# A change to a kernel

A Trainium2 kernel in Tile. Each change is traced through the code before it is run; then its result is given, and at the end why.

## The inputs

From the reference program:

~~~python
D_MODEL = 1024
BATCH = 1
SEQ = 1024
DEPTH = 2
DEC_BATCH = 1
DEC_SEQ = 1024
PAST_LEN = 128
HEAD_DIM = 64
A_HEADS = 8
B_HEADS = 8
B_KV_HEADS = 2
A_WIDTH = A_HEADS * HEAD_DIM
B_WIDTH = B_HEADS * HEAD_DIM
B_KV_WIDTH = B_KV_HEADS * HEAD_DIM
MIX_WIDTH = A_WIDTH + B_WIDTH
ATTN_IN = 3 * A_WIDTH + B_WIDTH + 2 * B_KV_WIDTH + MIX_WIDTH
DILATED_PATTERNS = ((128, 1), (512, 4), (2048, 16))
ROPE_THETA = 500000.0
ROPE_DIM = HEAD_DIM // 4
AXIAL_THETA = 10000.0
GRID_W = 64
Q_BLOCK = 128
POOL_WINDOWS = (2, 4, 8, 16)
POOL_GROUPS = 4
POOL_WIDTH = D_MODEL
POOL_GROUP_DIM = POOL_WIDTH // POOL_GROUPS
NORM_EPS = 1e-6
NEG_INF = -1e30
kernel_name = 'hybrid_dilated_axial_pool_encoder'
_drawn_inputs = setup_inputs
def setup_inputs(seed: int = 0) -> dict:
    key = jax.random.key(seed)
    ks = jax.random.split(key, 20)
    n_attn = (DEPTH + 1) // 2
    n_pool = DEPTH // 2
    f32 = jnp.float32
    nrm = lambda k, shp: jax.random.normal(k, shp, f32)
    return {
        'x_prompt': nrm(ks[0], (BATCH, SEQ, D_MODEL)),
        'x_sample': nrm(ks[1], (DEC_BATCH, DEC_SEQ, D_MODEL)),
        'c_prompt': nrm(ks[2], (BATCH, D_MODEL)),
        'c_sample': nrm(ks[3], (DEC_BATCH, D_MODEL)),
        'ada_w': nrm(ks[4], (DEPTH, D_MODEL, 3 * D_MODEL)) * (0.3 * D_MODEL ** -0.5),
        'ada_b': nrm(ks[5], (DEPTH, 3 * D_MODEL)) * 0.01,
        'pre_norm': 1.0 + 0.05 * nrm(ks[6], (DEPTH, D_MODEL)),
        'post_norm': 1.0 + 0.05 * nrm(ks[7], (DEPTH, D_MODEL)),
        'attn_w_in': nrm(ks[8], (n_attn, D_MODEL, ATTN_IN)) * D_MODEL ** -0.5,
        'attn_q_norm': 1.0 + 0.05 * nrm(ks[9], (n_attn, HEAD_DIM)),
        'attn_k_norm': 1.0 + 0.05 * nrm(ks[10], (n_attn, HEAD_DIM)),
        'attn_w_out': nrm(ks[11], (n_attn, MIX_WIDTH, D_MODEL)) * MIX_WIDTH ** -0.5,
        'pool_w_in': nrm(ks[12], (n_pool, D_MODEL, 2 * POOL_WIDTH)) * D_MODEL ** -0.5,
        'pool_w_grp': nrm(ks[13], (n_pool, POOL_GROUPS, POOL_GROUP_DIM, POOL_GROUP_DIM)) * POOL_GROUP_DIM ** -0.5,
        'pool_scale': 1.0 + 0.1 * nrm(ks[14], (n_pool, POOL_WIDTH)),
        'pool_w_out': nrm(ks[15], (n_pool, POOL_WIDTH, D_MODEL)) * POOL_WIDTH ** -0.5,
    }
def setup_inputs(seed=0):
    import zlib
    import numpy as np
    out = dict(_drawn_inputs(seed))
    spreads = {}
    factors = {'ada_b': 3.244,
     'pre_norm': 3.012,
     'post_norm': 4.116,
     'attn_q_norm': 8.0,
     'attn_k_norm': 8.0,
     'pool_scale': 3.119}
    for name, (base, spread) in spreads.items():
        noise = np.random.default_rng([zlib.crc32(name.encode()), seed]).standard_normal(out[name].shape)
        drawn = base * np.exp(spread * noise) if base else spread * noise
        out[name] = __import__('jax').numpy.asarray(drawn.astype(out[name].dtype))
    for name, factor in factors.items():
        out[name] = (out[name] * factor).astype(out[name].dtype)
    return out
~~~

## The kernel

This version passes the check below. Parts that the changes do not touch are left out, as marked.

~~~python
from contextlib import ExitStack
import concourse.bass as bass
from concourse import mybir
from concourse.masks import make_identity
F32 = mybir.dt.float32
F32R = mybir.dt.float32r
AF = mybir.ActivationFunctionType
ALU = mybir.AluOpType
AX = mybir.AxisListType.X
PSUM = bass.MemoryType.PSUM
P = 128
D = 1024
KT = 8
S = 1024
NT = 8
HD = 64
EPS = 1e-6
# ... lines 18 to 24 stand in the diff
    def tile(self, shape, dt, name, tag=None, bufs=None):
        for tags, p in self.pools:
            if tags is None or tag in tags:
                return p.tile(shape, dt, name=name, tag=tag, bufs=bufs) if tag else p.tile(shape, dt, name=name)
class Halves:
    def __init__(self, trunk, pool, lazy=False):
        self.make = lambda: [pool.tile([P, KT // 2, 2, S], F32R, name=trunk.n("hT"), tag="hT", bufs=2) for _ in range(2)]
        self.tiles = None if lazy else self.make()
    def __getitem__(self, at):
        self.tiles = self.tiles or self.make()
# ... lines 35 to 41 left out
class Trunk:
    def __init__(self, ctx, tc, t):
        self.ctx, self.tc, self.t = ctx, tc, t
        self.nc = tc.nc
        nc = self.nc
        self.base = ctx.enter_context(tc.tile_pool(name="base", bufs=1))
        self.psT = ctx.enter_context(tc.tile_pool(name="psT", bufs=3, space=PSUM))
        self.xi = {}
# ... lines 50 to 55 stand in the diff
        b = self.base
        self.identr = b.tile([P, P], F32R, name="identr")
        self.ident = self.identr.bitcast(F32)
        with tc.tile_pool(name="idt", bufs=1) as tp:
            idt = tp.tile([P, P], F32, name="idt")
            make_identity(nc, idt)
# ... lines 62 to 65 left out
        self.psum("A", "S")
        self.psum("B", "S")
        self.mod_d = self.dram.tile([2, 2, 3, D], F32, name="mod_d")
        self.x1_d = self.dram.tile([2, S, D], F32, name="x1_d")
        self.y_d = self.dram.tile([2, D, S], F32, name="y_d")
        self.hs_d = self.dram.tile([NT, 2, P, 4, P], F32, name="hs_d")
        self.v_d = [self.dram.tile([4, 288, P], F32, name=f"v_d{i}") for i in range(3)]
    def n(self, s):
        self.uid += 1
        return f"{s}_{self.uid}"
# ... lines 76 to 78 left out
    def psum(self, half, kind):
        if half in self.psX:
            self.psX[half][1].__exit__(None, None, None)
            del self.psX[half]
        if kind:
            c = self.tc.tile_pool(name=self.n("ps" + half), bufs=1, space=PSUM, reuse_waits="tile",
                                  side="left" if half == "A" else "right")
            self.psX[half] = (kind, c, c.__enter__())
    def ptile(self, kind):
        if kind == "J" and self.psX["B"][0] == "S":
            kind = "T"
        if kind in "TO":
            return (self.psO if kind == "O" else self.psT).tile([P, 512], F32, name=self.n(kind), tag=kind)
        pools = [p for k, c, p in self.psX.values() for _ in range(k.count(kind))]
        n = self.xi[kind] = self.xi.get(kind, 0) + 1
        pool = pools[n % len(pools)]
        return pool.tile([P, 1024 if kind == "S" else 512], F32, name=self.n(kind), tag=kind, bufs=pools.count(pool))
# ... lines 96 to 118 left out
    def ada_rows(self, l, c, o, W, ps, row, bias, f):
        nc, t = self.nc, self.t
        sl = slice(o, o + W)
        nc.sync.dma_start(bias, t["ada_b"][l : l + 1, D * c + o : D * c + o + W].to_broadcast([2, W]))
        if c > 0:
            nc.sync.dma_start(f, t["pre" if c == 1 else "post"][l : l + 1, sl].to_broadcast([2, W]))
# ... lines 125 to 132 left out
        self.dq.dma_start(self.mod_d[l, :, c, sl], row)
        yield
    def ada_src(self, l, c, i):
        o = D * c + 256 * i
        return self.t["ada_w"][l].rearrange("(k p) c -> p k c", p=P)[:, :, o : o + 256]
    def ada_first(self, ap, stage):
        nc, t = self.nc, self.t
        W = 512
# ... lines 141 to 146 stand in the diff
            for k in range(KT):
# ... lines 148 to 155 stand in the diff
                    for i in range(2):
                        nc.tensor.matmul(ps[c][0:34, W * i : W * i + W], self.cz[:, k, :], w[:, W * i : W * i + W],
                                         start=(k + e == 0), stop=(k + e == KT))
                if c == 1:
                    yield
            sb = ap.tile([34, D], F32, name=self.n("sb"), tag="v", bufs=2)
            nc.scalar.activation(sb[:, 0:W], ps[c][0:34, 0:W], AF.Copy)
            nc.vector.tensor_copy(sb[:, W:], ps[c][0:34, W:])
            T = self.ptile("T")[:, 0 : 34 * KT].rearrange("p (k e) -> p k e", e=34)
            for k in range(KT):
                nc.tensor.transpose(T[:, k, :], sb[:, k * P : (k + 1) * P], self.ident[0:34, 0:34])
            Tv = T.rearrange("p k e -> p e k")
            cv = col[:, :, c, :]
            nc.vector.tensor_tensor(cv, Tv[:, 0:2], cst[:, c : c + 1, :].to_broadcast([P, 2, KT]), ALU.add)
            nc.vector.tensor_tensor(cv, Tv[:, 32:34], cv, ALU.add)
            if c == 1:
                nc.vector.scalar_tensor_tensor(cv, cv, 1.0, cst[:, 2:3, :].to_broadcast([P, 2, KT]), op0=ALU.add,
                                               op1=ALU.mult)
    def mod_rows(self, ap):
        nc = self.nc
        T = self.ptile("T")
        nc.tensor.transpose(T[0:16, 0:P], self.col[:, 1].rearrange("p c k -> p (c k)"), self.ident)
        rows = ap.tile([16, P], F32, name="mrow0", tag="r2", bufs=2)
        nc.scalar.activation(rows, T[0:16, 0:P], AF.Copy)
        nc.sync.dma_start(self.mod_d[0, 1, 0:2].rearrange("c (k p) -> (c k) p", p=P), rows)
    def ada_rest(self, ap):
# ... lines 182 to 184 left out
        def step(load):
            if cur:
# ... lines 187 to 192 left out
                next(gen)
            if load and todo:
                l, c, i = todo.pop(0)
                w = self.load_block(ap, self.ada_src(l, c, i), step=False)
# ... lines 197 to 199 left out
                next(gen)
                cur.append((w, ps, gen))
        return step
    def mrow(self, pool, l, s, c, tag):
        r = pool.tile([P, D], F32, name=self.n("row"), tag=tag, bufs=1)
        self.nc.sync.dma_start(r, self.mod_d[l, s, c : c + 1, :].to_broadcast([P, D]))
        return r
    def h_tile(self, pool, x, g, sh, idm, put, junk=None, eng=None):
        nc = self.nc
        ss = pool.tile([P, 1], F32, name=self.n("ss"), tag="ss", bufs=6)
        if junk is None:
            junk = pool.tile([P, D], F32, name=self.n("jk"), tag="jk", bufs=2)
        nc.scalar.activation(junk, x, AF.Square, accum_out=ss)
        r = self.rstd(pool, ss, D, 1)
        nc.vector.scalar_tensor_tensor(x, x, r, g, op0=ALU.mult, op1=ALU.mult)
        (eng or nc.gpsimd).tensor_tensor(x, x, sh, ALU.add)
        for b in range(2):
# ... lines 217 to 223 stand in the diff
            if lo is not None:
                nc.vector.tensor_tensor(lo, Tv, hi.bitcast(F32), ALU.subtract)
            if done:
                done()
            yield
# ... lines 229 to 234 left out
    def put_stash(self, pool, i):
        def put(b):
            hl = pool.tile([P, 4, P], F32, name=self.n("hl"), tag="hl", bufs=2)
            return hl, None, lambda: self.nc.sync.dma_start(self.hs_d[i, b], hl)
        return put
    def split(self, hi, lo, src, dve_lo=False, act=False):
        nc = self.nc
        if act:
            nc.scalar.activation(hi, src, AF.Copy)
# ... lines 244 to 250 stand in the diff
            self.wi = wi
        w = (self.base if wi % 2 else wp).tile([P, 2, KT, 256], F32R, name=self.n("w"), tag="w", bufs=1)
# ... lines 253 to 265 stand in the diff
        return self.load_block(wp, src, z=2)
    def consts_B(self, ap, bp):
        nc, t = self.nc, self.t
# ... lines 269 to 279 stand in the diff
                tb = ap.tile([P, 2, NT, HD], F32, name=self.n("tb"), tag="P", bufs=TUNE["P"])
            gl = g[:, None, 0:32].to_broadcast([P, NT, 32])
            gh = g[:, None, 32:64].to_broadcast([P, NT, 32])
            nc.vector.tensor_tensor(tb[:, 0, :, 0:32], cs[:, 0], gl, ALU.mult)
            nc.vector.tensor_tensor(tb[:, 0, :, 32:64], cs[:, 0], gh, ALU.mult)
            nc.vector.scalar_tensor_tensor(tb[:, 1, :, 0:32], cs[:, 1], -1.0, gh, op0=ALU.mult, op1=ALU.mult)
            nc.vector.tensor_tensor(tb[:, 1, :, 32:64], cs[:, 1], gl, ALU.mult)
            self.ropB[nm] = tb
# ... lines 288 to 293 left out
        self.maskb = cp.tile([P, 4, 128], F32, name=self.n("maskb"), tag="maskb")
        nc.sync.dma_start(self.maskb, t["k_maskb"])
    def proj_tile(self, ps, hT, w, tt):
        nc = self.nc
        for k in range(KT):
            hi = hT[:, k, 0, tt * P : (tt + 1) * P]
# ... lines 300 to 308 stand in the diff
        nc.vector.scalar_tensor_tensor(out, out, 1.0, src, op0=ALU.add, op1=ALU.mult)
    def evac_J(self, ap, ps):
        x = ap.tile([P, 2, 256], F32, name=self.n("xj"), tag="r1", bufs=TUNE["r1"])
        self.nc.scalar.activation(x, ps, AF.Copy)
        return x
    def put_T(self, rows, dsts):
        nc = self.nc
        T = self.ptile("T")
        Tr = T.bitcast(F32R)
        for i, r in enumerate(rows):
            nc.tensor.transpose(Tr[:, i * P : (i + 1) * P], r, self.identr)
        for f in dsts:
            f(T)
    def dup(self, dst, at, view):
        def f(T):
            src = view(T)[at : at + HD]
            self.nc.scalar.activation(dst[0:HD], src, AF.Copy)
            if TUNE["dv"]:
                self.nc.vector.tensor_copy(dst[HD:P], src)
            else:
                self.nc.scalar.activation(dst[HD:P], src, AF.Copy)
        return f
    def unit_A(self, ap, subs, hT, j, out):
        nc = self.nc
        w = self.load_block(ap, self.t["win"][j])
        yield
        cp = subs["A"]
        st = {}
        st["q"] = ap.tile([P, S], F32R, name=self.n("qT"), tag="qT", bufs=4)
        st["qb"] = ap.tile([P, S], F32R, name=self.n("qT"), tag="qT", bufs=4)
        for nm in ("kh", "kl"):
            k = st[nm] = ap.tile([P, 4, 288], F32R, name=self.n(nm), tag="kk", bufs=4)
# ... lines 341 to 349 left out
        def trans(hf):
            hl = hls[2 * hf : 2 * hf + 2]
            sl = slice(hf * 512, hf * 512 + 512)
            def rows(c):
                return [hl[i // 2][:, i % 2, c].rearrange("p a d -> p (a d)") for i in range(4)]
            qb = st["qb"].rearrange("p (t r m) -> p r t m", t=8, r=4)[:, 2 * hf : 2 * hf + 2]
            self.put_T(rows(0), [
                lambda T: nc.scalar.activation(st["q"][:, sl], T, AF.Copy, scale=0.125),
                lambda T: nc.scalar.activation(qb, T.rearrange("p (r t m) -> p r t m", r=2, t=8), AF.Copy,
                                               scale=0.125)])
            self.put_T(rows(1), [self.dup(st[nm][:, 2 * hf : 2 * hf + 2, 16:272], HD * e,
                                          lambda T: T.rearrange("p (r u) -> p r u", r=2))
                                 for e, nm in enumerate(("kh", "kl"))])
        for pr in range(4):
# ... lines 364 to 371 left out
            ra = ap.tile([P, 2, 2, 16], F32, name=self.n("ra"), tag="r2", bufs=2)
            rb = ap.tile([P, 2, 2, 16], F32, name=self.n("rb"), tag="r2", bufs=2)
            tb = [self.ropA[:, i, 2 * pr : 2 * pr + 2, None, :] for i in range(2)]
            re = nc.gpsimd if TUNE["rp"] else nc.vector
            re.tensor_tensor(ra, qk[:, :, :, 0:16], tb[0].to_broadcast([P, 2, 2, 16]), ALU.mult)
            re.tensor_tensor(rb[:, :, :, 0:8], qk[:, :, :, 8:16], tb[1][:, :, :, 0:8].to_broadcast([P, 2, 2, 8]), ALU.mult)
            re.tensor_tensor(rb[:, :, :, 8:16], qk[:, :, :, 0:8], tb[1][:, :, :, 8:16].to_broadcast([P, 2, 2, 8]), ALU.mult)
            re.tensor_tensor(qk[:, :, :, 0:16], ra, rb, ALU.add)
            hl = ap.tile([P, 2, 2, 2, HD], F32R, name=self.n("hl"), tag="rhl", bufs=2)
            nc.vector.tensor_copy(hl[:, :, :, 0, :], qk)
            nc.gpsimd.tensor_tensor(hl[:, :, :, 1, :], qk, hl[:, :, :, 0, :].bitcast(F32), ALU.subtract)
            hls.append(hl)
# ... lines 384 to 394 left out
    def b_norm(self, ap, bp, x, tb, pr, fast=False):
        nc = self.nc
        sq = bp.tile([P, 2, 2, HD], F32, name=self.n("sq"), tag="r2", bufs=2)
        if fast:
# ... lines 399 to 404 left out
        nc.vector.tensor_tensor(x, x, r[:, :, :, None].to_broadcast([P, 2, 2, HD]), ALU.mult)
        b = bp.tile([P, 2, 2, HD], F32, name=self.n("bb"), tag="r2", bufs=2)
        sl = slice(2 * pr, 2 * pr + 2)
        def tv(c, lo, n):
            return tb[:, c, sl, None, lo : lo + n].to_broadcast([P, 2, 2, n])
        nc.gpsimd.tensor_tensor(b[:, :, :, 0:32], x[:, :, :, 32:64], tv(1, 0, 32), ALU.mult)
        nc.gpsimd.tensor_tensor(b[:, :, :, 32:64], x[:, :, :, 0:32], tv(1, 32, 32), ALU.mult)
        (nc.vector if fast or TUNE["bx"] < 1 else nc.gpsimd).tensor_tensor(x, x, tv(0, 0, HD), ALU.mult)
        (nc.vector if fast or TUNE["bx"] < 2 else nc.gpsimd).tensor_tensor(x, x, b, ALU.add)
        return x
    def unit_KV(self, ap, subs, hT, out):
        nc = self.nc
        w = self.kvw or self.load_block(ap, self.t["win"][8], True)
        yield
        sts = []
        for h in range(2):
            st = {}
            st["kh"] = ap.tile([P, S], F32R, name=self.n("kh"), tag="kk", bufs=4)
            st["kl"] = ap.tile([P, S], F32R, name=self.n("kl"), tag="kk", bufs=4)
            st["v"] = ap.tile([P, NT, P], F32R, name=self.n("v"), tag="v", bufs=2)
            sts.append(st)
        def trans(pr, h, hl):
            sl = slice(256 * pr, 256 * pr + 256)
            rows = [hl[:, i % 2, 2 * (i // 2) : 2 * (i // 2) + 2, :].rearrange("p a d -> p (a d)")
                    for i in range(4)]
            self.put_T(rows, [
                lambda T: nc.scalar.activation(sts[h]["kh"][:, sl], T[:, 0:256], AF.Copy),
                lambda T: nc.scalar.activation(sts[h]["kl"][:, sl], T[:, 256:512], AF.Copy)])
        todo = []
        for pr in range(4):
# ... lines 435 to 442 left out
            x = self.b_norm(ap, subs["B"], xj[:, :, 0:128].rearrange("p a (b d) -> p a b d", b=2),
                            self.ropB["gk"], pr, True)
            for h in range(2):
                hl = ap.tile([P, 2, 4, HD], F32R, name=self.n("hl"), tag="rhl", bufs=2)
                kb = x[:, :, h : h + 1, :].to_broadcast([P, 2, 2, HD])
                nc.vector.tensor_copy(hl[:, :, 0:2, :], kb)
                nc.vector.tensor_tensor(hl[:, :, 2:4, :], kb, hl[:, :, 0:2, :].bitcast(F32), ALU.subtract)
                todo.append((pr, h, hl))
# ... lines 451 to 454 left out
                nc.gpsimd.tensor_tensor(vs[:, :, HD:P], pv, vs[:, :, 0:HD].bitcast(F32), ALU.subtract)
            yield
        for a in todo:
            trans(*a)
        for h in range(2):
            out[("KV", h)] = sts[h]
# ... lines 461 to 467 stand in the diff
        gs = [gp[:, :, HD * h : HD * h + HD] for h in range(2)]
        hls = []
        def trans(hf):
            hl = hls[2 * hf : 2 * hf + 2]
            sl = slice(hf * 512, hf * 512 + 512)
            for h in range(2):
                self.put_T([hl[i // 2][:, i % 2, 2 * h : 2 * h + 2, :].rearrange("p a d -> p (a d)")
                            for i in range(4)],
                           [lambda T: nc.scalar.activation(qs[h][:, sl], T, AF.Copy)])
        for pr in range(4):
# ... lines 478 to 483 left out
            if i == 0:
                hl4 = ap.tile([P, 4, 2, 4, HD], F32R, name=self.n("hl"), tag="E", bufs=1) if pr == 0 else hl4
                hl = hl4[:, pr]
            else:
                hl = ap.tile([P, 2, 4, HD], F32R, name=self.n("hl"), tag="rhl", bufs=2)
            xj = self.evac_J(ap, ps)
            x = self.b_norm(ap, subs["B"], xj[:, :, 0:128].rearrange("p a (b d) -> p a b d", b=2),
                            self.ropB["gq"], pr, i == 0)
            hv = hl.rearrange("p a (b c) d -> p a b c d", c=2)
# ... lines 493 to 495 left out
            hls.append(hl)
            yield
        trans(1)
        for h in range(2):
            kv = out[("KV", (2 * i + h) // 4)]
            out[("B", 2 * i + h)] = {"q": qs[h], "g": gs[h], "kh": kv["kh"], "kl": kv["kl"], "v": kv["v"]}
        yield
    def layer0(self, s, hT, ap, side, after_proj, open2, run_h, first=None):
# ... lines 504 to 506 left out
        subs["B"] = ap
# ... lines 508 to 510 left out
        heads = [("B", h) for h in range(8)] + [("A", j) for j in range(8)]
        slots = [(h, i) for h in heads for i in range(8 if h[0] == "B" else 4)]
        due = {}
        for n, (h, i) in enumerate(slots):
# ... lines 515 to 517 left out
        for i in range(4):
            units.append((self.unit_P(ap, subs, hT, i, out), due[("B", 2 * i)]))
# ... lines 520 to 523 left out
        prev = None
        for ui, (u, d) in enumerate(units):
            if d > 0:
                for i in range(NSTEP):
                    at = int(2 * (prev + (d - prev) * (i + 0.5) / NSTEP - TUNE["lead"]))
                    fill.setdefault(max(0, min(2 * d - 1, at)), []).append(ui)
# ... lines 530 to 539 stand in the diff
        if s == 0:
            subs["M_ctx"], mp = self.pool("subM", side)
            fresh = set()
            def steps(u):
                if u not in fresh:
                    fresh.add(u)
                    next(gens[u])
                for _ in range(2 * (KT // CK)):
                    next(gens[u])
            first(mp, steps)
        for u in gens[:2]:
            for _ in u:
                pass
        if s == 1:
            self.psum("A", "HH")
            self.psum("B", "J")
        self.psum("C", "H")
        next(gens[2])
        E = ap.tile([P, 2 * ZB + 1, P], F32R, name=self.n("E"), tag="E", bufs=1)
        nc.gpsimd.memset(E[:, ZB, :].bitcast(F32), 0.0)
# ... lines 560 to 562 left out
        marks = [max(1, NSTEP * (i + 1) // 9) for i in range(7)]
        last = {"B": 4, "A": 12}
        def adv(ui):
            k = stepped[ui] = stepped.get(ui, 0) + 1
            if ui == 5 and k == 1:
                if s == 0:
# ... lines 569 to 575 stand in the diff
            if k == marks[-1] and ui + 1 < len(gens) and ui + 1 not in started:
                started.add(ui + 1)
                next(gens[ui + 1])
# ... lines 579 to 585 stand in the diff
            st = out[h]
            q = st["q"][:, i * P : (i + 1) * P]
            ps = [self.ptile("H") for _ in range(2)]
# ... lines 589 to 595 stand in the diff
                stat[h] = ap.tile([P, NT, 2], F32, name=self.n("den"), tag="den", bufs=3)
            p = ap.tile([P, S], F32, name=self.n("P"), tag="P", bufs=TUNE["P"])
            for c in range(2):
                nc.scalar.activation(p[:, c * 512 : (c + 1) * 512], ps[c], AF.Exp, bias=mx[:, 2:3],
                                     accum_out=stat[h][:, i, c : c + 1])
            Pt[(h, i)] = p
        def evac(T):
            e = 4 * (ecount[0] % NE)
            ecount[0] += 1
            ov = [bass.AP(tensor=E.tensor, offset=E[:, e + 2 * x].offset, ap=[E.ap[0], [(ZB + 1) * P, 2], [1, 2 * P]])
                  for x in range(2)]
            Tv = T.rearrange("p (a c) -> p a c", a=2)
            nc.scalar.activation(ov[0], Tv, AF.Copy)
            nc.vector.tensor_tensor(ov[1], Tv, ov[0].bitcast(F32), ALU.subtract)
            return e
        def pairs(e, x, c):
            at = c * (ZB + 1) + e + 2 * x
            return E[:, at : at + 2, :]
        def band(e, x, c):
            lo = e + 2 * x
            hi = ZB + 1 + lo
            a, b = ((lo, ZB), (lo + 1, hi), (ZB, hi + 1))[c]
            return E[:, a : b + 1 : b - a, :]
        Ot = {}
        def kstep_B(h, g, kp):
            st = out[h]
            T = self.ptile("T")
            for e in range(2):
                for i in range(2):
                    nc.tensor.transpose(T[:, (2 * e + i) * P : (2 * e + i + 1) * P],
                                        Pt[(h, 2 * g + i)][:, (2 * kp + e) * P : (2 * kp + e + 1) * P],
                                        self.ident)
            ex = evac(T)
            def pv():
# ... lines 630 to 633 left out
                for e in range(2):
                    kk = 2 * kp + e
                    nc.tensor.matmul(O, st["v"][:, kk, :], pairs(ex, 0, e), start=(kk == 0), stop=False)
                    nc.tensor.matmul(O, st["v"][:, kk, :], pairs(ex, 1, e), start=False, stop=(kk == 7))
# ... lines 638 to 641 left out
        def finish_B(h, g, O, st):
# ... lines 643 to 649 left out
            nc.vector.tensor_tensor(sg, sg, R2[:, :, None].to_broadcast([P, 4, HD]), ALU.mult)
# ... lines 651 to 655 left out
            G = self.ptile("T")
# ... lines 657 to 661 left out
            if g == 1:
                ch = HD * h[1] + 512
                self.dq.dma_start(self.y_d[s, ch : ch + HD, :], X[h][HD:P, :])
        def slot_A(n, h, r):
            st = out[h]
            cp = subs["A"]
            ps = [self.ptile("H").rearrange("p (i k) -> p i k", i=2) for _ in range(2)]
            for i in range(2):
                for kk, nm in enumerate(("kh", "kl")):
                    ct = 2 * r + i
                    nc.tensor.matmul(ps[0][:, i, :], st["q"][:, P * ct : P * ct + P], st[nm][:, r, 16:272],
                                     start=(kk == 0), stop=(kk == 1))
            for i in range(2):
                for kk, nm in enumerate(("kh", "kl")):
                    t = 2 * r + i
                    kb = st[nm][:, :, 32 * t : 32 * t + 64].rearrange("p r (h v) -> p h r v", h=2)
                    self.lastS = nc.tensor.matmul(ps[1][:, i, :], st["qb"][:, P * t : P * t + P], kb,
                                     start=(kk == 0), stop=(kk == 1))
            if r == 0:
                stat[h] = ap.tile([P, 2, 2, NT], F32, name=self.n("st"), tag="st", bufs=2)
            sx = stat[h]
            nm_ = ap.tile([P, 2, 2], F32, name=self.n("nm"), tag="nm", bufs=4)
# ... lines 684 to 694 left out
            p = ap.tile([P, S], F32, name=self.n("P"), tag="P", bufs=TUNE["P"])
# ... lines 696 to 702 left out
        def kstep_A(h, r, b):
            st = out[h]
            T = self.ptile("T")
            p = Pt[(h, r)]
            for x in range(2):
                for y in range(2):
                    i, c = (y, x) if b == 0 else (x, y)
                    nc.tensor.transpose(T[:, (2 * x + y) * P : (2 * x + y + 1) * P],
                                        p[:, b, i, c * P : (c + 1) * P], self.ident)
            ex = evac(T)
# ... lines 713 to 746 left out
        def finish_A(h):
# ... lines 748 to 766 left out
            nc.vector.scalar_tensor_tensor(w, w, 0.5, R[:, None, :].to_broadcast([P, 2, NT]), op0=ALU.mult,
                                           op1=ALU.mult)
            gg = ap.tile([P, NT, 2, HD], F32, name=self.n("gg"), tag="X", bufs=1)
            nc.gpsimd.tensor_tensor(gg[:, :, 0, :], st["g"], w[:, 0, :, None].to_broadcast([P, NT, HD]), ALU.mult)
            nc.vector.tensor_tensor(gg[:, :, 1, :], st["g"], w[:, 1, :, None].to_broadcast([P, NT, HD]), ALU.mult)
            for f in range(2):
                G = self.ptile("T")
# ... lines 774 to 784 left out
            X["last"] = z
            self.dq.dma_start(self.y_d[s, ch : ch + HD, :], z[HD:P])
        pend, ks = [], []
        for n in range(len(slots) + 2):
            new = []
            if n < len(slots):
                h, i = slots[n]
                if n == 64:
                    self.psum("C", "J")
                if h[0] == "B":
# ... lines 795 to 800 left out
            if n == len(slots) - 1:
                self.psum("A", "S")
                pre = self.out_pre(s, ap, after_proj.wo)
            for e in range(2):
                pv = None
                if ks:
                    k = ks.pop(0)
                    pv = k[0](*k[1:])
                for ui in fill.get(2 * n + e, []):
                    adv(ui)
                if len(pend) >= (TUNE["lag"] if n < 64 else TUNE["lagA"]):
                    pend.pop(0)()
                    if len(pend) > 1 and n >= 64 and TUNE["lagA"] == 1:
# ... lines 814 to 816 left out
            ks += new
        while ks:
            k = ks.pop(0)
# ... lines 820 to 824 left out
        pre = pre[1](X["last"])
        subs["A_ctx"].__exit__(None, None, None)
        return pre
    def load_wout(self, ap, wo):
        nc, t = self.nc, self.t
        for k in range(KT):
            for q in range(2):
# ... lines 832 to 838 stand in the diff
        nc.sync.dma_start(st, self.y_d[s].rearrange("(k p) c -> p k c", p=P)[:, k0:k1, i * P : (i + 1) * P])
        nc.scalar.activation(hi, st, AF.Copy)
        nc.vector.tensor_tensor(lo, st, hi.bitcast(F32), ALU.subtract)
    def out_mm(self, ps, yh, q, wo, k, first, last):
        nc = self.nc
        for c in range(2):
            cs = slice(512 * c, 512 * c + 512)
            nc.tensor.matmul(ps[:, cs], yh[:, 0, q, :], wo[:, k, 0, cs], start=first, stop=False)
            nc.tensor.matmul(ps[:, cs], yh[:, 0, q, :], wo[:, k, 1, cs], start=False, stop=False)
            nc.tensor.matmul(ps[:, cs], yh[:, 1, q, :], wo[:, k, 0, cs], start=False, stop=last)
    def out_pre(self, s, ap, wo):
        nc = self.nc
        yw = [p.tile([P, 2, 2, KT, P], F32R, name=self.n("yw"), tag="w", bufs=1) for p in (ap, self.base)]
        yhs = [yw[i // 2][:, i % 2] for i in range(4)]
        pss = []
        def load(i):
            for k0, k1 in ((0, 3), (4, 8)):
# ... lines 856 to 861 stand in the diff
                    self.out_mm(ps, yhs[i], k, wo, k, k == 0, False)
            pss.append(ps)
        load(0)
        load(1)
        mms(0, self.lastS)
        load(2)
        load(3)
        y3 = [ap.tile([P, 2, P], F32, name=self.n("y3"), tag="ws", bufs=3) for _ in range(2)]
# ... lines 870 to 872 left out
        def finish(z):
# ... lines 874 to 876 left out
            for i in range(4):
                hi, lo, src = yhs[i][:, 0, 3, :], yhs[i][:, 1, 3, :], y3[i // 2][:, i % 2]
                nc.scalar.activation(hi, src, AF.Copy)
                nc.vector.tensor_tensor(lo, src, hi.bitcast(F32), ALU.subtract)
                if i < 2:
                    self.out_mm(pss[i], yhs[i], 3, wo, 3, False, True)
            return pss, yhs
        return mms, finish
    def outproj0(self, s, wo, op, hN, pre, prefetch):
# ... lines 886 to 890 left out
        ys, xt, xo = {}, {}, {}
        def load(i):
            if i < NT:
                xt[i] = op.tile([P, D], F32, name=self.n("xt"), tag="xt", bufs=TUNE["xt"])
                nc.sync.dma_start(xt[i], xsrc[i])
# ... lines 896 to 901 left out
        def load_o(i):
            if s == 0 and i < NT:
                xo[i] = op.tile([P, D], F32, name=self.n("xo"), tag="xo", bufs=2)
                nc.sync.dma_start(xo[i], xos[i // 2, i % 2])
        def run_h(c):
            for _ in range(c):
                while hq:
                    try:
                        next(hq[0])
                        break
                    except StopIteration:
                        hq.pop(0)
# ... lines 914 to 917 left out
        if s == 0:
            g0, sh0 = self.mrow(op, 0, 1, 1, "g0"), self.mrow(op, 0, 1, 0, "sh0")
        load(2)
        g1, sh1 = self.mrow(op, 1, s, 1, "g1"), self.mrow(op, 1, s, 0, "sh1")
# ... lines 922 to 924 left out
        for i in range(NT):
# ... lines 926 to 928 left out
            if i < 2:
                ps = pre[0][i]
                run_h(4)
            else:
                ps = self.ptile("S")
                for k in range(KT):
                    yh, q = (pre[1][i], k) if i < 4 else (ys[i][k // 4], k % 4)
                    self.out_mm(ps, yh, q, wo, k, k == 0, k == KT - 1)
                    if k % 2 == 1:
                        run_h(1)
                        if i >= 4:
                            next(pf, None)
            if s == 0:
                jx = op.tile([P, D], F32, name=self.n("jx"), tag="jx", bufs=1)
                hq.append(self.h_tile(op, xo[i], g0, sh0, self.ident, self.put_hT(hN, i), jx,
                                      nc.vector if TUNE["ov"] else None))
            ss = op.tile([P, 1], F32, name=self.n("ss"), tag="ss", bufs=6)
            jk = op.tile([P, D], F32, name=self.n("jk"), tag="jk", bufs=1)
            nc.scalar.activation(jk, ps, AF.Square, accum_out=ss)
            r = self.rstd(op, ss, D, 1)
            nc.vector.scalar_tensor_tensor(jk, ps, r, pg, op0=ALU.mult, op1=ALU.mult)
            (nc.vector if i >= NT - TUNE["lv"] else nc.gpsimd).tensor_tensor(xt[i], jk, xt[i], ALU.add)
            nc.sync.dma_start(x1o[i], xt[i])
            put = self.put_stash(op, i) if s == 0 else self.put_hT(hN, i)
            hq.append(self.h_tile(op, xt[i], g1, sh1, perm, put, jk, nc.vector if i >= NT - TUNE["lv"] else None))
        for _ in pf:
            pass
        return run_h
    def layer1(self, s, hT, lp, hp, run_h, open_l2):
        wp = lp
        nc, t = self.nc, self.t
        kvw, self.kvw = self.kvw, None
        wu0 = kvw or self.l1_block(wp, t["pwin"][0])
        if s == 0:
            for i in range(NT):
                h = lp.tile([P, 2, 4, P], F32, name=self.n("h"), tag=("sg1", "wa")[i % 2], bufs=2)
                for b in range(2):
                    nc.sync.dma_start(h[:, b], self.hs_d[i, b])
                    hi, lo = (hT[:, 4 * b : 4 * b + 4, e, i * P : i * P + P] for e in range(2))
                    nc.scalar.activation(hi, h[:, b], AF.Copy)
                    (nc.gpsimd if b and i % 2 else nc.vector).tensor_tensor(lo, h[:, b], hi.bitcast(F32), ALU.subtract)
        outap = t["yp"] if s == 0 else t["ys"]
        def lin_c(ps, w, ct, c):
            cs = slice(512 * c, 512 * c + 512)
            ws = slice(P * ct, P * ct + P)
            for k in range(KT):
                nc.tensor.matmul(ps[:, cs], w[:, 0, k, ws], hT[:, k, 0, cs], start=(k == 0), stop=False)
                nc.tensor.matmul(ps[:, cs], w[:, 0, k, ws], hT[:, k, 1, cs], start=False, stop=False)
                nc.tensor.matmul(ps[:, cs], w[:, 1, k, ws], hT[:, k, 0, cs], start=False, stop=(k == KT - 1))
        def lin(w, ct):
            ps = self.ptile("S")
# ... lines 980 to 982 left out
        def lin_both(w):
            pss = [self.ptile("S") for _ in range(2)]
            for c in range(2):
                for ct in range(2):
                    lin_c(pss[ct], w, ct, c)
                    if c == 0 and run_h:
                        run_h(2)
# ... lines 990 to 993 left out
        m = lp.tile([P, NT, D], F32, name=self.n("m"), tag="m", bufs=1)
        pg = self.mrow(lp, 1, s, 2, "pgb")
        H = 8
        def pool_ct(g, ps, p):
            hw = WINS[g] // 2
            u = lp.tile([P, S + 2 * H], F32, name=self.n("u"), tag="u", bufs=2)
            nc.gpsimd.memset(u[:, 0:H], 0.0)
            nc.gpsimd.memset(u[:, H + S :], 0.0)
            nc.scalar.activation(u[:, H : H + S], ps, AF.Copy)
            cur = u
            step = 1
            lo, hi = H, H + S
            a = lp.tile([P, S + 2 * H], F32, name=self.n("wa"), tag="wa", bufs=2)
            ext = hw - 1
            pw = nc.gpsimd if TUNE["pw"] else nc.vector
            pw.tensor_tensor(a[:, H - ext : H + S + ext], u[:, H - ext - 1 : H + S + ext - 1],
                                    u[:, H - ext : H + S + ext], ALU.add)
            step = 1
            cur = a
            while step < hw:
                b = lp.tile([P, S + 2 * H], F32, name=self.n("wa"), tag="wa", bufs=2)
                ext -= step
                pw.tensor_tensor(b[:, H - ext : H + S + ext],
                                        cur[:, H - ext - step : H + S + ext - step],
                                        cur[:, H - ext + step : H + S + ext + step], ALU.add)
                cur = b
                step *= 2
            wv = cur[:, H : H + S]
# ... lines 1022 to 1025 left out
            nc.vector.scalar_tensor_tensor(wv, wv, 1.0 / WINS[g], u[:, H : H + S], op0=ALU.mult, op1=ALU.subtract)
# ... lines 1027 to 1033 left out
        def mixed(g, pT, sgs, wg, ys):
            yT = []
            for ct in range(2):
                ps = self.ptile("S")
                ws = slice(P * ct, P * ct + P)
                for c in range(2):
                    cs = slice(512 * c, 512 * c + 512)
                    for k in range(2):
                        nc.tensor.matmul(ps[:, cs], wg[:, 0, k, ws], pT[k][:, 0, cs], start=(k == 0), stop=False)
                        nc.tensor.matmul(ps[:, cs], wg[:, 0, k, ws], pT[k][:, 1, cs], start=False, stop=False)
                        nc.tensor.matmul(ps[:, cs], wg[:, 1, k, ws], pT[k][:, 0, cs], start=False, stop=(k == 1))
# ... lines 1045 to 1052 left out
        def outp(parts, first, last, xs=None):
            for i in range(NT):
                ps = self.ptile("S")
                ts = slice(P * i, P * i + P)
                kk = [(yT[k], k, wo) for yT, wo in parts for k in range(2)]
                for n, (y, k, wo) in enumerate(kk):
                    for c in range(2):
                        cs = slice(512 * c, 512 * c + 512)
                        wv = [wo[:, e, 4 * k + 2 * c : 4 * k + 2 * c + 2, :].rearrange("p a c -> p (a c)")
# ... lines 1062 to 1064 left out
                        nc.tensor.matmul(ps[:, cs], y[:, 1, ts], wv[0], start=False, stop=(n == len(kk) - 1))
# ... lines 1066 to 1070 left out
                if last:
                    ss = lp.tile([P, 1], F32, name=self.n("ss"), tag="ss", bufs=4)
                    if xs:
                        xt = xs[i]
                    else:
                        xt = lp.tile([P, S + 2 * H], F32, name=self.n("xt"), tag="u", bufs=2)[:, 0:D]
                        nc.sync.dma_start(xt, self.x1_d[s, i * P : (i + 1) * P, :])
                    junk = lp.tile([P, D], F32, name=self.n("junk"), tag="yf", bufs=1)
                    nc.scalar.activation(junk, mi, AF.Square, accum_out=ss)
                    r = self.rstd(lp, ss, D, 1)
                    nc.vector.scalar_tensor_tensor(mi, mi, r, pg, op0=ALU.mult, op1=ALU.mult)
                    eng = nc.vector if xs and i % 2 else nc.gpsimd
                    eng.tensor_tensor(xt, xt, mi, ALU.add)
                    nc.sync.dma_start(outap[i * P : (i + 1) * P, :], xt)
        prev = []
        wu = wu0
        for g in range(4):
            tail = s == 0 and g == 3
            wo = None
            if g and not tail:
                prev[0] = (prev[0][0], self.l1_block(wp, t["pwout"][g - 1]))
# ... lines 1092 to 1097 left out
            wgt = self.l1_block(wp, t["pwin"][2 * g + 1])
            wg = lp.tile([P, 2, 2, 256], F32R, name=self.n("wg"), tag="wg", bufs=1)
            ws = lp.tile([P, 2, 256], F32, name=self.n("ws"), tag="ws", bufs=3)
            nc.sync.dma_start(ws, t["pgrp"][g].rearrange("(k p) n -> p k n", p=P))
            self.split(wg[:, 0], wg[:, 1], ws)
# ... lines 1103 to 1105 left out
            elif tail:
                prev[0] = (prev[0][0], self.l1_block(wp, t["pwout"][2]))
            if g < 3:
                wu = self.l1_block(wp, t["pwin"][2 * g + 2])
            elif s == 1:
                wo = self.l1_block(wp, t["pwout"][3])
            sgs = [gate_ct(lin(wgt, ct)) for ct in range(2)]
            if g == 3:
                if s == 1:
                    self.kvw = self.l1_block(wp, t["pwin"][0])
                else:
                    wo = self.l1_block(wp, t["pwout"][3])
# ... lines 1118 to 1126 left out
            prev.append((mixed(g, pT, sgs, wg, ys), wo))
        outp(prev, False, True, xs)
    def start(self, ap, bp, stage, hT, steps):
        nc = self.nc
        self.ada_prep(ap, bp)
        xv = self.t["xp"].rearrange("(hf p r) d -> r hf p d", hf=2, r=4)
        xs = {}
        def load_x(i, tag, bufs):
            xs[i] = ap.tile([P, D], F32, name=self.n("xt"), tag=tag, bufs=bufs)
            nc.sync.dma_start(xs[i], xv[i // 2, i % 2])
        def norm_x(i):
            x = xs[i]
            ss = ap.tile([P, 1], F32, name=self.n("ss"), tag="ss", bufs=6)
            junk = ap.tile([P, D], F32, name=self.n("jk"), tag="v", bufs=2)
            nc.scalar.activation(junk, x, AF.Square, accum_out=ss)
            r = self.rstd(ap, ss, D, 1)
            if i in TUNE["nx"]:
# ... lines 1144 to 1146 left out
        def trans(f, k):
            T = self.ptile("T")
            for i in range(4):
                nc.tensor.transpose(T[:, i * P : (i + 1) * P], xs[4 * f + i][:, k * P : (k + 1) * P], self.ident)
            return T
        def affine(f, k, src, tmp):
            g, sh = self.col[:, 0, 1, k : k + 1], self.col[:, 0, 0, k : k + 1]
            hi, lo = (hT[:, k, e, 512 * f : 512 * f + 512] for e in range(2))
            nc.scalar.activation(hi, src, AF.Identity, scale=g, bias=sh)
            nc.vector.tensor_scalar(tmp, src, g, sh, op0=ALU.mult, op1=ALU.add)
            (nc.gpsimd if k % 3 == 1 else nc.vector).tensor_tensor(lo, tmp, hi.bitcast(F32), ALU.subtract)
# ... lines 1158 to 1161 left out
        next(ada)
        out = []
        for q, _ in enumerate(self.block_gen(ap, ap, self.t["win"][8], True, out=out, z=2, bufs=2, tags=("r1", "rhl"),
                                              act=TUNE["wa"])):
            pass
        self.kvw = out[0]
        for i in range(4, NT):
            load_x(i, *(("P", TUNE["P"]) if i < 6 else ("X", 1) if i == 6 else ("sg", 2)))
# ... lines 1170 to 1174 left out
        xT = [ap.tile([P, 2, 512], F32, name=self.n("xT"), tag="vb", bufs=2) for _ in range(2)]
        xE = ap.tile([P, 4, 512], F32, name=self.n("xT"), tag="E", bufs=1)
# ... lines 1177 to 1179 left out
        for k in range(KT):
            if k < 7:
                next(ada)
            T = trans(0, k)
# ... lines 1184 to 1187 left out
        for _ in ada:
# ... lines 1189 to 1197 left out
        for u in range(2):
            for pr in range(2):
                steps(u)
                for k in range(4 * u + 2 * pr, 4 * u + 2 * pr + 2):
                    T = trans(1, k)
                    tmp = ap.tile([P, 512], F32, name=self.n("xT"), tag="vb", bufs=2)
                    affine(1, k, T, tmp)
    def run(self):
# ... lines 1206 to 1210 left out
        for s in range(2):
# ... lines 1212 to 1228 left out
            def after():
                c_hT.__exit__(None, None, None)
                st["c"], wp = self.pool("wo", L)
                after.wo = wp.tile([P, KT, 2, D], F32R, name=self.n("wo"))
# ... lines 1233 to 1244 left out
            run_h = self.outproj0(s, after.wo, op, hT, pre, prefetch)
# ... lines 1246 to 1271 left out
def _consts():
# ... lines 1273 to 1297 left out
    A = np.zeros((2, S, 16), f)
# ... lines 1299 to 1302 left out
    cc, sc = cs(pos % 64, 32, 10000.0)
    B = np.stack([np.concatenate([cr, cc], 1), np.concatenate([sr, sc], 1)])
    _CONST["k_ropB"] = np.ascontiguousarray(B[:, tok].transpose(1, 0, 2, 3))
    E = np.ones((2, 4, 8), f)
# ... lines 1307 to 1370 left out
~~~

## The check

Each version is built for the chip and then run in the instruction-level simulator with its race detector on. The run must end, and the outputs must be finite and agree with the reference within bounds. A version can fail by a data race, a semaphore race, a deadlock, NaN or inf, wrong values, a read of memory that it has not written, or a refusal by the build. The simulator fills memory that was never written with NaN and refuses most reads of bytes that still belong to an earlier tile. Tile gives a tile its slot at its first write; tiles of one tag take their slots in the order in which the code first writes them, while other ready work may be reordered; a deadlock over slots is found when the kernel is built. The race detector takes semaphore waits and drains, with what follows from them, as order. Queue order serves between TensorE's matmuls and transposes, except in the row-tile case below; on another engine it does not order a compute instruction's write after an earlier compute instruction's read, whatever the distance. It also counts as data races, when nothing orders them, two engines on one PSUM bank and 32-partition quadrant, reads included; two matmuls from different row tiles of one tiling mode into one bank and quadrant; and two Pool instructions in which different Q7 cores both read or both write the same 16 partitions, the cores being counted from each operand's start partition. A wait on an engine's compute instruction covers its earlier compute instructions. Most reads of SBUF or PSUM bytes last written under another tensor's name are refused, padding included.

## Change 1, to the kernel above

~~~diff
--- before.py
+++ after.py
@@ -18,7 +18,7 @@
 WINS = (2, 4, 8, 16)
 CK = 4
 ATT1 = ("kk", "v", "r1", "r2", "rhl", "bss", "rv", "rr", "X", "P", "s4", "th")
-TUNE = dict(lead=0.0, k0=7, dq=0, wn=4, xt=2, lag=1, lagA=1, r1=2, rp=0, bx=2, pw=1, lv=2, al=5, xv=0, nx=(), wa=1, dv=0, ov=0, P=3, E=2)
+TUNE = dict(lead=0.0, k0=7, dq=0, wn=4, xt=2, lag=1, lagA=1, r1=2, rp=0, bx=2, pw=1, lv=2, p1=0,ph=1,h0=4, wl=(0,0,1), wh=(0,), al=5, xv=0, nx=(), wa=1, dv=0, ov=0, P=3, E=2)
 class Pools:
     def __init__(self, *pools):
         self.pools = pools
@@ -50,6 +50,8 @@
         self.psO = ctx.enter_context(tc.tile_pool(name="psO", bufs=1, space=PSUM))
         self.dram = ctx.enter_context(tc.tile_pool(name="dram", bufs=1, space=bass.MemoryType.DRAM))
         self.uid = 0
+        self.pin = False
+        self.raw = None
         self.wi = 0
         self.kvw = None
         self.dq = {0: nc.sync, 1: nc.scalar, 2: nc.gpsimd}[TUNE["dq"]]
@@ -141,6 +143,7 @@
         cst = ap.tile([P, 3, KT], F32, name="cst")
         nc.sync.dma_start(cst, t["adaT"])
         col = self.col = self.apool.tile([P, 2, 2, KT], F32, name="col")
+        hl = ap.tile([P, 2, 2, D], F32R, name="ahl", tag="w", bufs=1)
         ps = {}
         for c in (1, 0):
             ps[c] = self.ptile("S")
@@ -148,8 +151,10 @@
                 nc.sync.dma_start(stage[c][:, k], t["ada_w"][0, k * P : (k + 1) * P, D * c : D * c + D])
         for c in (1, 0):
             for k in range(KT):
-                hi = ap.tile([P, D], F32R, name=self.n("ah"), tag="kk", bufs=4)
-                lo = ap.tile([P, D], F32R, name=self.n("al"), tag="kk", bufs=4)
+                if k % 2:
+                    hi, lo = (ap.tile([P, D], F32R, name=self.n("ah"), tag="kk", bufs=4) for _ in range(2))
+                else:
+                    hi, lo = hl[:, k // 2 % 2, 0], hl[:, k // 2 % 2, 1]
                 nc.scalar.activation(hi, stage[c][:, k], AF.Copy)
                 (nc.gpsimd if k % 4 == TUNE["al"] else nc.vector).tensor_tensor(lo, stage[c][:, k], hi.bitcast(F32), ALU.subtract)
                 for e, w in enumerate((hi, lo)):
@@ -217,7 +222,9 @@
             T = self.ptile("T")
             for k in range(4):
                 kk = 4 * b + k
-                nc.tensor.transpose(T[:, k * P : (k + 1) * P], x[:, kk * P : (kk + 1) * P], idm)
+                x_ = nc.tensor.transpose(T[:, k * P : (k + 1) * P], x[:, kk * P : (kk + 1) * P], idm)
+                if k == 0 and self.pin:
+                    self.tc.keep_in_program_order(x_)
             hi, lo, done = put(b)
             Tv = T.rearrange("p (k c) -> p k c", k=4)
             nc.scalar.activation(hi, Tv, AF.Copy)
@@ -244,7 +251,7 @@
         else:
             nc.vector.tensor_copy(hi, src)
         (nc.vector if dve_lo else nc.gpsimd).tensor_tensor(lo, src, hi.bitcast(F32), ALU.subtract)
-    def block_gen(self, wp, sp, src, fast=False, step=True, out=None, z=1, bufs=3, tags=("ws",), act=False):
+    def block_gen(self, wp, sp, src, fast=False, step=True, out=None, z=1, bufs=3, tags=("ws",), act=False, raw=None):
         nc = self.nc
         wi = self.wi + 1
         if step:
@@ -253,13 +260,16 @@
         out.append(w)
         for q in range(KT // z):
             ks = slice(z * q, z * q + z)
-            ws = sp.tile([P, z, 256], F32, name=self.n("ws"), tag=tags[q % len(tags)], bufs=bufs)
-            nc.sync.dma_start(ws, src[:, ks, :])
+            if raw:
+                ws = raw[z * q // 4][:, z * q % 4 : z * q % 4 + z]
+            else:
+                ws = sp.tile([P, z, 256], F32, name=self.n("ws"), tag=tags[q % len(tags)], bufs=bufs)
+                nc.sync.dma_start(ws, src[:, ks, :])
             self.split(w[:, 0, ks], w[:, 1, ks], ws, fast and q % 2 == 0, act)
             yield
-    def load_block(self, wp, src, fast=False, step=True, z=1, bufs=3):
+    def load_block(self, wp, src, fast=False, step=True, z=1, bufs=3, raw=None):
         out = []
-        for _ in self.block_gen(wp, wp, src, fast, step, out, z, bufs):
+        for _ in self.block_gen(wp, wp, src, fast, step, out, z, bufs, raw=raw):
             pass
         return out[0]
     def l1_block(self, wp, src):
@@ -269,11 +279,11 @@
         cs = ap.tile([P, 2, NT, 32], F32, name=self.n("ropB0"), tag="X", bufs=1)
         nc.sync.dma_start(cs, t["k_ropB"])
         self.ropB = {}
-        for nm, sc in (("gq", 0.125), ("gk", 1.0)):
-            g0 = ap.tile([P, HD], F32, name=self.n("g0"), tag="r2", bufs=2)
-            nc.sync.dma_start(g0, t[nm].to_broadcast([P, HD]))
-            g = ap.tile([P, HD], F32, name=self.n("g1"), tag="r2", bufs=2)
-            nc.vector.tensor_scalar_mul(g, g0, sc)
+        gt = ap.tile([P, 3, HD], F32, name=self.n("g0"), tag="r2", bufs=2)
+        for i, nm in enumerate(("gq", "gk")):
+            nc.sync.dma_start(gt[:, i], t[nm].to_broadcast([P, HD]))
+        nc.vector.tensor_scalar_mul(gt[:, 2], gt[:, 0], 0.125)
+        for nm, g in (("gq", gt[:, 2]), ("gk", gt[:, 1])):
             if nm == "gq":
                 tb = bp.tile([P, 2, NT, HD], F32, name=self.n("tb"), tag="s4", bufs=1)
             else:
@@ -300,9 +310,10 @@
             lo = hT[:, k, 1, tt * P : (tt + 1) * P]
             nc.tensor.matmul(ps, hi, w[:, 0, k, :], start=(k == 0), stop=False)
             nc.tensor.matmul(ps, hi, w[:, 1, k, :], start=False, stop=False)
-            nc.tensor.matmul(ps, lo, w[:, 0, k, :], start=False, stop=(k == KT - 1))
+            last = nc.tensor.matmul(ps, lo, w[:, 0, k, :], start=False, stop=(k == KT - 1))
             if k % CK == CK - 1 and k < KT - 1:
                 yield
+        self.lastP = last
     def silu2(self, out, src):
         nc = self.nc
         nc.scalar.activation(out, src, AF.Tanh, scale=0.5)
@@ -461,7 +472,8 @@
         yield
     def unit_P(self, ap, subs, hT, i, out):
         nc = self.nc
-        w = self.load_block(ap, self.t["win"][9 + i], i == 0)
+        raw, self.raw = self.raw, None
+        w = self.load_block(ap, self.t["win"][9 + i], i == 0, raw=raw, z=2 if raw else 1)
         yield
         qs = [ap.tile([P, S], F32R, name=self.n("qT"), tag="qT", bufs=4) for _ in range(2)]
         gp = ap.tile([P, NT, P], F32, name=self.n("g"), tag="sg", bufs=2)
@@ -530,10 +542,16 @@
             prev = d
         gens = [u for u, _ in units]
         if s == 1:
+            self.raw = [ap.tile([P, 4, 256], F32, name=self.n("raw"), tag="P", bufs=TUNE["P"]) for _ in range(2)]
+            for f in range(2):
+                nc.sync.dma_start(self.raw[f], self.t["win"][9][:, 4 * f : 4 * f + 4, :])
             next(gens[0])
-            for _ in gens[0]:
-                run_h(1)
+            self.pin = TUNE["ph"]
+            for n, _ in enumerate(gens[0]):
+                if n >= TUNE["h0"]:
+                    run_h(1)
             run_h(40)
+            self.pin = False
             open2()
         NE = TUNE["E"]
         ZB = 4 * NE
@@ -569,7 +587,11 @@
                     subs["M_ctx"].__exit__(None, None, None)
                 subs["A_ctx"], subs["A"] = self.pool("subA", side)
                 self.consts_A(subs["A"])
-            next(gens[ui], None)
+            if ui == 2 and k <= 2 and TUNE["p1"]:
+                with self.tc.issue_after((self.lastP if TUNE["p1"] == 1 else self.firstS).ins):
+                    next(gens[ui], None)
+            else:
+                next(gens[ui], None)
             if rest and ui in (2, 3, 4):
                 if k in marks:
                     rest(k != marks[-1])
@@ -579,7 +601,9 @@
             if k == NSTEP and ui == 12:
                 after_proj()
                 self.psum("C", None)
-                self.psum("B", "S")
+                self.psum("B", "H")
+                self.psum("C", "H")
+                self.xi["H"] = 0
         stat = {}
         Pt = {}
         def slot_B(n, h, i):
@@ -589,7 +613,9 @@
             mx = ap.tile([P, 3], F32, name=self.n("mx"), tag="mx", bufs=4)
             for c in range(2):
                 for kk, nm in enumerate(("kh", "kl")):
-                    nc.tensor.matmul(ps[c], q, st[nm][:, c * 512 : (c + 1) * 512], start=(kk == 0), stop=(kk == 1))
+                    x = nc.tensor.matmul(ps[c], q, st[nm][:, c * 512 : (c + 1) * 512], start=(kk == 0), stop=(kk == 1))
+                    if n == 0:
+                        self.firstS = x
                 nc.vector.tensor_reduce(mx[:, c : c + 1], ps[c], axis=AX, op=ALU.max, negate=True)
             nc.vector.tensor_tensor(mx[:, 2:3], mx[:, 0:1], mx[:, 1:2], ALU.min)
             if i == 0:
@@ -832,7 +858,8 @@
                 c = slice(512 * q, 512 * q + 512)
                 ws = ap.tile([P, 512], F32, name=self.n("wos"), tag=("r1", "rhl")[q], bufs=2)
                 nc.sync.dma_start(ws, t["wout"][k * P : (k + 1) * P, c])
-                self.split(wo[:, k, 0, c], wo[:, k, 1, c], ws, q == 0)
+                j = 2 * k + q
+                self.split(wo[:, k, 0, c], wo[:, k, 1, c], ws, TUNE["wl"][j % len(TUNE["wl"])], TUNE["wh"][j % len(TUNE["wh"])])
     def load_y(self, s, i, st, yh, k0, k1, q0):
         nc = self.nc
         hi, lo = yh[:, 0, q0 : q0 + k1 - k0], yh[:, 1, q0 : q0 + k1 - k0]
@@ -856,6 +883,9 @@
                 y0 = ap.tile([P, k1 - k0, P], F32, name=self.n("y0"), tag=("r1", "rhl")[i % 2], bufs=2)
                 self.load_y(s, i, y0, yhs[i], k0, k1, k0)
         def mms(i, after):
+            if i == 1:
+                self.psum("C", None)
+                self.psum("B", "S")
             with self.tc.issue_after(after.ins):
                 ps = self.ptile("S")
                 for k in (0, 1, 2, 4, 5, 6, 7):
~~~

### Trace

1. Hunks in order.
 - TUNE gains p1, ph, h0, wl and wh.
 - `pin` and `raw` are initialised.
 - `ada_first`: `hl` [P,2,2,1024] F32R, tag "w", bufs 1. Even k use it, odd k keep tag "kk".
 - `h_tile`: the first transpose of each half may be pinned.
 - `block_gen`/`load_block`: `raw` source, used with z=2.
 - `consts_B`: `gt` [P,3,64], tag "r2", replaces g0/g1.
 - `proj_tile`: stores `lastP`.
 - `unit_P`: consumes `self.raw`.
 - `layer0`, s=1: two `raw` tiles in tag "P", `run_h` delayed by h0=4, pinning on.
 - `adv`: p1 branch; after unit 12, B="H", C="H", `xi["H"]=0`.
 - `slot_B`: stores `firstS`.
 - `load_wout`: engine pattern for the splits.
 - `mms`: at i=1 closes C and opens B as "S".

2. `ada_first` rotation. k=0 gives `hl[:,0]`, k=2 gives `hl[:,1]`, k=4 gives `hl[:,0]`, k=6 gives `hl[:,1]`, and then c=0 repeats. Does k=4 overwrite operands that the k=0 matmuls still read? Both are accesses to one tracked tile, so the ACT write of hi and the DVE write of lo wait for those matmuls. `hl[:, a, 0]` is [P,1024], the shape of the old tile. Its size is 2·2·1024·4 = 16 KiB, equal to `w` at 2·8·256·4 = 16 KiB. No growth of the slot.

3. Tag "w" is single-buffered. Does a weight block need it while `hl` lives? The block for win[8] raises `wi` from 0 to 1, so it goes to `self.base`. The next block, wi=2, goes to `ap` and belongs to a unit first entered by `steps`, after `for _ in ada:`. `hl` depends on nothing in that block. Closed.

4. `consts_B`. `gt` is 3·64·4 = 768 B, below the 1024 B of `sq` in tag "r2". DMAs write columns 0 and 1, DVE writes column 2 from column 0, and the table ops read columns 2 and 1. Every byte read has a writer under the name `gt`. Immediates and SBUF operands are legal on DVE.

5. `raw`. Each tile is 4·256·4 = 4 KiB, the size of a P tile. Tag "P" has three slots: the `gk` table may hold one and raw takes two. Is a fourth needed before raw is consumed? P tiles of `slot_B` come after gens[:2]. Index check with z=2: q=0 reads raw[0][:,0:2], q=1 raw[0][:,2:4], q=2 raw[1][:,0:2], q=3 raw[1][:,2:4]. All 8 k are covered. "P" is in ATT1, while the "w" destination is requested only after `open2()`. The first `unit_P` takes raw and clears it. For s=0 raw is None and z stays 1.

6. Delayed `run_h`. Can unit_KV project token tile 7 before `hT` has it? In `outproj0` each i adds two h_tiles of two yields, and four calls are made per i, so i=7's two generators remain, `xo[7]` first. In unit_KV a pair takes 2·(KT//CK)=4 yields, by the count in `steps`. n=0..3 is pair 0. `run_h` starts at n=4, so `xo[7]` is finished at n=5. Tile 7 belongs to pair 3, from n=12. A lag of one more i would need six calls, and n=4..11 supplies eight. Covered.

7. Pinning. `keep_in_program_order(x_)` touches only a transpose's position. T slots are requested in code order already, so an in-order transpose follows the same order. p1=0 leaves the `issue_after` branch dead, so `lastP` and `firstS` matter nowhere.

8. Banks after unit 12. psT takes 3, psO 1, A "HH" 2, leaving B 1 and C 1: total 8. C closes before B, matching the right-hand stack, then B and C reopen. `ptile("H")` forms [A,A,B,C]: n=1 gives A, n=2 B, n=3 C, n=4 A. Pool A has bufs 2 and the others 1. Two score tiles per slot never need more than those four banks. Could a "J" request follow, which B="H" no longer redirects to T? Units are KV, four P and eight A, so unit 12 is the last and its projections are done at k==NSTEP. The printed finishers ask for T. Closed on the printed lines.

9. S banks. At the last slot A becomes "S", two banks: 3+1+2+1+1 = 8. `mms(0)` finds pools=[A], so it uses A. `mms(1)` closes C and reopens B as "S": 3+1+2+2 = 8. The reopening waits for the H readers by tile release.

10. Which pool does `mms(1)` get? B is reinserted in the dict after A, so pools=[A,B] and index n%2 decides. Printed S calls before s=0's `mms(0)` are the two of `ada_first`, which gives n=3 for `mms(0)` and n=4 for `mms(1)`, hence A again. Some lines of `start` that might call S are left out. Is sharing A fatal? `pss[0]` is released after `finish` adds k=3 and `outproj0` evacuates it with Square and scalar_tensor_tensor.

11. Those instructions read `yhs[0]`, `wo`, `pss[0]` and, in the scalar_tensor_tensor, `r` and `pg`, none of them produced by `pss[1]`. Tile may place ready work ahead of a blocked first write, so `pss[0]` can finish, be released, and then `pss[1]` be written. A cycle needs an `op` tile placed over `yhs[1]` or another `ap` tile that `mms(1)` reads. The placement of `op` is in left-out lines. This stays a possible deadlock, not a shown one.

12. `load_wout`. j=2k+q runs 0..15; wl picks DVE for lo at j%3==2, Pool otherwise, and wh is always 0, so hi is on DVE. All operands are SBUF, so Pool can access them. Each lo reads its hi through a tracked dependency.

13. Forecast. No race, unwritten read or arithmetic change follows from the printed lines. The riskiest new access is `mms(1)`'s S tile. Its slot can be freed by `pss[0]`'s independent completion, if the count is even, or it is bank pair B otherwise. A deadlock there is the main residual risk, and a pass is somewhat likelier.

Verdict before the run: it passes the check (chance of passing: 60 in 100).

### Result

The version deadlocked.

~~~text
DeadlockException: Deadlock detected!
Tile S_1683_10605 (needed by I-10606, InstMatmult from kernel.py::873) is waiting for a slot of tag 'S' of pool 'psA_1658' (bufs=1); all of that tag's slots are held by S_1665_10439.
If the tiles on a line above must be live at the same time, raise bufs= for their tag or give some of them another tag.
  line 1397, in kernel: with tile.TileContext(nc, schedule_with_timeline_sim=True) as tc:
~~~

## Trying a fix

Step 10 found this: S_1683 is the tile of `mms(1)`, sent by the running count of `self.xi["S"]` to pool psA_1658, whose one slot S_1665 of `mms(0)` holds, although `self.psum("B", "S")` has just opened B. The repair must make that call's count odd.

~~~diff
--- before.py
+++ after.py
@@ -887,4 +887,5 @@
                 self.psum("C", None)
                 self.psum("B", "S")
+                self.xi["S"] = 0
             with self.tc.issue_after(after.ins):
                 ps = self.ptile("S")
~~~

Reinsertion leaves `psX` in the order A, B, so a count restarted at 0 gives `mms(1)` n=1 and pool B, then A and B in turn for `outproj0`. Both partial sums then have their own two banks, at an unchanged total of eight. B's reopening waits only for score readers that come earlier in the code. The main risk is a second slot or space fault in left-out lines that this deadlock hid; a pass is likelier. Chance of passing: 83 in 100.

The patched version passed the check.

The run confirms that `mms(1)` needed pool B; it does not show what kept `pss[0]` from release, and the patched version was not run on a chip. The patch cures the fault for the check and gives up no part of the change and no overlap. "The repair must make that call's count odd" is too strong: taking B directly, or reversing the pool order for an even count, would also serve.

## Why change 1 failed

The deciding rule comes from the code of `ptile` and the message: an index modulo the pool list need not pick the free pool once that list grows between two requests. Before the change `adv` opened B as "S" and the last slot opened A as "S", both ahead of `mms(0)`. Two consecutive counts over a list of two always picked different pools, whatever the starting count.

On a chip. The build stops while the instructions are being ordered, so no program exists and nothing reaches a chip.

The trace in hindsight. Step 10 reached the right spot: "n=3 for `mms(0)` and n=4 for `mms(1)`, hence A again." Step 11 then discounted it: "`pss[0]` can finish, be released, and then `pss[1]` be written." That assumed the scheduler would carry the k=3 matmuls and the whole evacuation past the blocked `mms(1)`. It was never shown, and the message refutes it for this build: `pss[0]` still held the slot when nothing more could be placed.

The printed code argues against relying on that. The loop in `finish` uses both `pss[0]` and `pss[1]`, so the call of `mms(1)`, which stands in left-out lines, comes before that use of `pss[1]`. Only `outproj0` evacuates `pss[0]`, into tiles of a further pool `op`, whose placement step 11 itself left open.

Step 13 listed the collision as the main residual risk yet forecast a pass, although the only printed count led to it. Its "bank pair B otherwise" makes safety depend on the parity of a counter that nothing in the printed lines resets. Step 8 holds on the H banks: the patched version keeps them and passes.

To carry over. When a change opens a second pool between two requests that share a round-robin counter, compute the index for each request. If both land in one single-buffer pool while the first tile is still unfinished, treat that as a deadlock unless its release is shown to be independent.
